# A change to a kernel

A Trainium2 kernel in raw Bass. Each change is traced through the code before it is run; then its result is given, and at the end why.

## The inputs

From the reference program:

~~~python
D_MODEL = 1024
BATCH = 1
SEQ = 256
DEPTH = 2
HEAD_DIM = 64
H_MLA = 8
H_MOBA = 8
MLA_WIDTH = H_MLA * HEAD_DIM
MOBA_WIDTH = H_MOBA * HEAD_DIM
D_MIX = MLA_WIDTH + MOBA_WIDTH
Q_LORA = 256
KV_LORA = 128
NOPE_DIM = 64
ROPE_DIM = 32
V_DIM = HEAD_DIM
QK_DIM = NOPE_DIM + ROPE_DIM
ROPE_THETA = 10000.0
MOBA_BLOCK = 256
MOBA_TOPK = 3
Q_BLOCK = 128
MOBA_Q_CHUNK = 64
N_BUCKETS = 32
REL_MAX_DIST = 4096
EPS = 1e-6
IN_SPLITS = (Q_LORA, KV_LORA, ROPE_DIM, MLA_WIDTH, MOBA_WIDTH, MOBA_WIDTH, MOBA_WIDTH, MOBA_WIDTH)
IN_OFFSETS = (Q_LORA,
              Q_LORA + KV_LORA,
              Q_LORA + KV_LORA + ROPE_DIM,
              Q_LORA + KV_LORA + ROPE_DIM + MLA_WIDTH,
              Q_LORA + KV_LORA + ROPE_DIM + MLA_WIDTH + MOBA_WIDTH,
              Q_LORA + KV_LORA + ROPE_DIM + MLA_WIDTH + 2 * MOBA_WIDTH,
              Q_LORA + KV_LORA + ROPE_DIM + MLA_WIDTH + 3 * MOBA_WIDTH)
GRID_W = 64
BLOCK = 128
NA_HEADS = 8
NA_ROW_K = 8
NA_COL_K = 16
def setup_inputs(seed=0):
    out = dict(first_inputs(seed))
    for name, value in second_inputs(seed + 1).items():
        if name != "x":
            out[name + "_2"] = value
    return out
def setup_inputs(seed=0):
    import zlib
    import numpy as np
    out = dict(_drawn_inputs(seed))
    spreads = {}
    factors = {'norm_g': 4.2,
     'b_ada': 2.977,
     'mla_q_norm_g': 8.0,
     'mla_kv_norm_g': 3.878,
     'mla_q_g': 8.0,
     'mla_k_g': 8.0,
     'moba_q_g': 8.0,
     'moba_k_g': 8.0,
     'sw_sink_2': 21.624,
     'ffn2_post_g_2': 9.765,
     'ffn1_pre_g_2': 6.285,
     'ffn1_post_g_2': 8.0,
     'mix_pre_g_2': 2.815,
     'diff_lambda_k1_2': 7.085,
     'diff_subln_g_2': 4.478,
     'b_gate_2': 5.745,
     'mix_post_g_2': 4.425}
    for name, (base, spread) in spreads.items():
        noise = np.random.default_rng([zlib.crc32(name.encode()), seed]).standard_normal(out[name].shape)
        drawn = base * np.exp(spread * noise) if base else spread * noise
        out[name] = __import__('jax').numpy.asarray(drawn.astype(out[name].dtype))
    for name, factor in factors.items():
        out[name] = (out[name] * factor).astype(out[name].dtype)
    return out
~~~

## The kernel

This version passes the check below. Parts that the changes do not touch are left out, as marked.

~~~python
from collections import deque
from contextlib import ExitStack
import numpy as np
import concourse.bass as bass
from concourse import mybir
F = mybir.dt.float32
R = mybir.dt.float32r
I32 = mybir.dt.int32
ALU = mybir.AluOpType
ACT = mybir.ActivationFunctionType
AX = mybir.AxisListType.X
DM = 1024
# ... lines 13 to 18 left out
AHEAD = 3
STAG = 3
# ... lines 21 to 59 left out
    def up(self, kind, *what):
        self.count[kind] = self.value[(kind, *what)] = self.count.get(kind, 0) + 1
        return self.sem(kind), 1
# ... lines 63 to 65 left out
    def at(self, kind, *what):
        return self.sem(kind), self.value[(kind, *what)] if self.known else 1
# ... lines 68 to 70 left out
    def then_inc(self, *a):
        return self
# ... lines 73 to 79 left out
    def wait_ge(self, sem, value):
        if self.seen.get(sem.name, 0) < value:
            self.seen[sem.name] = value
            self.e.wait_ge(sem, value)
# ... lines 84 to 129 left out
class Stream:
    def __init__(self, plan, ahead):
        self.plan, self.ahead, self.taken, self.next, self.freed = plan, ahead, 0, 0, 0
    def lead(self, n):
        self.next += n
        return range(self.next - n, self.next)
    def take(self):
# ... lines 137 to 139 left out
        while self.next < len(self.plan):
            split = self.plan[self.next][4]
# ... lines 142 to 146 left out
    def early(self, n):
        due = []
        while self.next < len(self.plan):
            split = self.plan[self.next][4]
# ... lines 151 to 155 left out
def groups(nk, n, head, tail):
    per = 1024 // n
    chunks = [(c0, min(per, nk - c0)) for c0 in range(0, nk, per)]
    tail = min(tail, len(chunks) - head)
# ... lines 160 to 173 left out
def build(nc, d, out, ctx):
# ... lines 175 to 177 left out
    up, at, landed = sig.up, sig.at, sig.landed
    banks = [ctx.enter_context(nc.psum_tensor(f"pb{i}", [128, 512], F))[:, :] for i in range(8)]
# ... lines 180 to 182 left out
    xt_h, xt_l = sb("xt_h", [128, 8, 256], R), sb("xt_l", [128, 8, 256], R)
# ... lines 184 to 190 left out
    b1 = ExitStack()
    th1 = [sb(f"th{i}", [128, 512], F, b1) for i in range(2)]
    z0 = sb("z0", [128, 2, 416], F, b1)
    mq = sb("mq", [128, 2, 768], F, b1)
    mkv = sb("mkv", [128, 2, 1024], F, b1)
    mk = sb("mk", [128, 2, 768], F, b1)
    qkv = sb("qkv", [128, 2, 1536], F, b1)
    sg = sb("sg", [128, 2, DM], F, b1)
    qt = sb("qt", [128, 8, 256], F, b1)
    kt = sb("kt", [128, 8, 256], F, b1)
    mbias = sb("mbias", [128, 8, 256], F, b1)
    ob = sb("ob", [128, 2, DM], F, b1)
    xc_h, xc_l = sb("xc_h", [128, 3, 256], R, b1), sb("xc_l", [128, 3, 256], R, b1)
    mod = sb("mod", [128, 2, 32], F, b1)
    pb1 = [sb(f"pb_{i}", [128, 512], F, b1) for i in range(3)]
    pt1 = [sb(f"pt_{i}", [128, 512], F, b1) for i in range(2)]
    acc = sb("acc", [128, DM], F, b1)
    rope = sb("rope", [128, 2, 64], F, b1)
    ang = sb("ang", [128, 8, 32], F, b1)
    posi = sb("posi", [128, 2], I32, b1)
    krg = sb("krg", [128, 2, 64], F, b1)
    dg = sb("dg", [128, 512], F, b1)
    relb = sb("relb", [32, 8], F, b1)
    cg, gp = sb("cg", [128, 8], F, b1), sb("gp", [128, 4], F, b1)
# ... lines 215 to 220 stand in the diff
    b2 = ExitStack()
    ctx.enter_context(b2)
    th2 = [sb(f"ti{i}", [128, 512], F, b2) for i in range(3)]
    ring = [sb(f"ring{i}", [128, DM], F, b2) for i in range(2)]
    few = sb("few", [128, 64], F, b2)
    lam, sk, rk = few[:, 0:4], few[:, 16:32], [few[:, 32 + 8 * i:40 + 8 * i] for i in range(2)]
    fx = ExitStack()
    big_h, big_l = sb("big_h", [128, 22, 256], R, fx), sb("big_l", [128, 22, 256], R, fx)
    sgt = [sb(f"sgt{i}", [128, 2, 512], F, fx) for i in range(2)]
    hid = [sb(f"hid{i}", [128, 2, 512], F, fx) for i in range(2)]
    yf = sb("yf", [128, 2, DM], F, fx)
# ... lines 232 to 248 left out
    XT, XC, BIG, XB = (xt_h, xt_l), (xc_h, xc_l), (big_h, big_l), (xb_h, xb_l)
# ... lines 250 to 268 left out
    def stat(n, *name):
        if name not in stat_of:
            stat_of[name] = stat_of.get("next", 0)
            stat_of["next"] = stat_of[name] + n
            assert stat_of["next"] <= NSTAT, stat_of["next"]
        return st[:, stat_of[name]:stat_of[name] + n]
# ... lines 275 to 338 left out
    def pe(e):
# ... lines 340 to 346 left out
        def tr(o, a):
            n = a.shape[0]
            return e.transpose(o, a, ident[0:n, 0:n])
# ... lines 350 to 354 left out
        def rot(*read_by):
            turn_no[0] += 1
            return open_bank(4 + (turn_no[0] - 1) % 3, read_by)
# ... lines 358 to 365 left out
        def gemm(g, x, k0, key, src, n0, n, by, head=1, tail=1, between=None, mid=None, roll=0):
            wv = src.rearrange("(c p) n -> p c n", p=128)
            nk = wv.shape[1]
            pair_no[0] += 1
            first_bank = 2 * ((pair_no[0] - 1) % 2)
            for gi, group in enumerate(groups(nk, n, head, tail)):
                taken = [take(wv[:, (c0 + roll) % nk:(c0 + roll) % nk + kk, n0:n0 + n], kk, n,
                              ("mm", g, 1) if c0 + kk == nk else None) for c0, kk in group]
                for t in range(2):
                    o = banks[first_bank + t][:, 0:n]
                    for (c0, kk), (c, hi, lo) in zip(group, taken):
                        for k in range(kk):
                            kx, final = k0 + c0 + k, c0 + k == nk - 1
                            xh, xl = (v[:, kx, t * 128:t * 128 + 128] for v in x)
                            if c0 + k == 0:
                                open_bank(first_bank + t, (by, g, t))
                            w.wait_ge(*at("xh", *key(t, kx)))
                            w.wait_ge(*at("hi", c))
                            mm(o, xh, hi[:, k, :], c0 + k == 0, False)
                            w.wait_ge(*at("lo", c))
                            mm(o, xh, lo[:, k, :], False, False)
                            w.wait_ge(*at("xl", *key(t, kx)))
                            last = mm(o, xl, hi[:, k, :], False, final)
                            if final:
                                last.then_inc(*up("mm", g, t))
                            elif t == 1 and k == kk - 1:
                                last.then_inc(*up("w", c))
                    if gi == 0 and t == 0 and between:
                        between()
                if mid and gi == 1:
                    mid()
                for _ in taken:
                    side.fill()
                    later.fill()
        def to_xt(s, src, nch, ready, by="xl"):
            for c in range(0, nch, 2):
                m = min(2, nch - c)
                if s == ("x", 0) and first_bank_of(c):
                    b = open_bank(first_bank_of(c), (by, s, c + m - 1))
                else:
                    b = rot(by, s, c + m - 1)
                for j in range(m):
                    for t in range(2):
                        for k in ready(c + j, t):
                            w.wait_ge(*at(*k))
                        last = tr(b[:, j * 256 + t * 128:j * 256 + t * 128 + 128], src(c + j, t))
                last.then_inc(*up("tr", s, c))
        def to_xt_rows(s, src, t, ready, m):
            for c in range(0, 8, m):
# ... lines 415 to 418 left out
                for j in range(m):
                    for k in ready(c + j):
                        w.wait_ge(*at(*k))
                    last = tr(b[:, j * 128:j * 128 + 128], src(c + j))
                last.then_inc(*up("tr", s, t, c))
        def turn_heads(s, src, nblk, width, ready):
            for j in range(0, nblk, 2):
                m = min(2, nblk - j)
                b = rot("qk", s, j)
                for i in range(m):
                    for t in range(2):
                        for k in ready(t):
                            w.wait_ge(*at(*k))
                        last = tr(b[0:width, i * 256 + t * 128:i * 256 + t * 128 + 128], src(j + i, t))
                last.then_inc(*up("tr", s, j))
        def attention(name, l, ready, vready):
            line = UNITS[name, l]
            a = (name, l)
            for k in range(NU + 3):
                if 2 <= k <= NU + 1:
# ... lines 439 to 448 left out
                    for j in range(nj):
                        for c in range(nk // 128):
                            last = tr(b[:, j * 256 + c * 128:j * 256 + c * 128 + 128],
                                      p[:, j * 256 + c * 128:j * 256 + c * 128 + 128])
                    last.then_inc(*up("pt", *a, u))
                if k < NU:
# ... lines 455 to 458 left out
                    for j, u in enumerate(line[k][1]):
                        last = mm(b[:, j * 256:j * 256 + u["nk"]], u["q"], u["k"], True, True)
                    last.then_inc(*up("sc", *a, k))
                if k >= 3:
# ... lines 463 to 470 left out
                    for j in range(1 if name == "diff" else 2):
                        u = pr[j]
                        for c in range(u["nk"] // 128):
                            last = mm(banks[7][:, u["o"] * u["dv"]:u["o"] * u["dv"] + u["dv"]],
                                      pt[:, j * 256 + c * 128:j * 256 + c * 128 + 128], u["v"](c), c == 0,
                                      c == u["nk"] // 128 - 1)
                    last.then_inc(*up("pv", *a, i))
# ... lines 478 to 495 left out
        def turn_row(l, j):
            if j >= 4:
                return
            b = rot("mod", l, j)
# ... lines 500 to 502 left out
            for f in range(4):
                last = mm(b[:, f:f + 1], a[:, f * 128:f * 128 + 128], ones_col, True, True)
            last.then_inc(*up("turn", l, j))
        pbuf = {}
        b = rot("ccol")
        w.wait_ge(*at("id"))
        w.wait_ge(*at("c"))
        tr(b[:, 0:8], rows[0:8, :]).then_inc(*up("ctr"))
        list(rows_of_ada(0, 0))
        b = rot("cols")
        w.wait_ge(*at("rows"))
        tr(b[:, 0:126], rows[0:126, :]).then_inc(*up("rtr"))
        turn_row(0, 0)
        turn_row(0, 1)
        list(rows_of_ada(0, 2))
# ... lines 518 to 535 stand in the diff
                w.wait_ge(*at("oh"))
                mm(b[0:8, :], relb[:, :], mq[0:32, 0, 0:512], True, True).then_inc(*up("relmm"))
            gemm(("qb", l), XT, 0, xkey, win, 928, 512, "eva")
            to_xt(("c", l), lambda c, t: z0[:, t, c * 128:c * 128 + 128], 3, lambda c, t: [("zn", l, t, 1)])
            gemm(("kb", l), XT, 0, xkey, win, 1440, 512, "eva")
            gemm(("vb", l), XT, 0, xkey, win, 1952, 512, "eva")
            side.drain()
            if l == 0:
                later.over(17)
            turn_heads(("mobaq", l), lambda j, t: qkv[:, t, j * 128:j * 128 + 128], 4, 128,
                       lambda t: [("nrm", "qb", l, t)])
            turn_heads(("mobak", l), lambda j, t: qkv[:, t, 512 + j * 128:512 + j * 128 + 128], 4, 128,
                       lambda t: [("nrm", "kb", l, t)])
            side.add(attention("moba", l, [("qk", ("mobaq", l), 2), ("qk", ("mobak", l), 2)],
                               [("eva", ("vb", l), 1)]), NU + 3)
            side.over(7)
            gemm(("q0", l), XC, 0, ckey, d["mla_w_uq"][l], 0, 512, "eva")
            gemm(("q1", l), XC, 0, ckey, d["mla_w_uq"][l], 512, 256, "eva")
            gemm(("kv0", l), XC, 2, ckey, d["mla_w_ukv"][l], 0, 512, "eva")
            gemm(("kv1", l), XC, 2, ckey, d["mla_w_ukv"][l], 512, 512, "eva")
# ... lines 556 to 606 left out
        def mixer(s, l):
            key = lambda t, kx: (s, t, kx)
            win = d["w_in_2"][l]
            turn_h(s, None, 0)
            for i, nm in enumerate(("qa", "ka", "va")):
                gemm((s, nm), XT, 0, key, win, i * 512, 512, "eva", head=1 if i else STAG,
                     between=None if i else lambda: turn_h(s, None, 1))
# ... lines 614 to 637 left out
            def branch(n, src, ready):
                def turn_o():
                    to_xt((s, "br", n), lambda c, t: src[:, t, c * 128:c * 128 + 128], 4, ready)
                for n0 in (0, 512):
                    gemm((s, "gate", n, n0), XT, 0, key, win, 3840 + n * DM + n0, 512, "evd",
                         mid=turn_o if n0 == 0 else None)
# ... lines 644 to 670 left out
        ps, pts = Ring(pb2), Ring(pt2)
# ... lines 672 to 679 left out
    def act(e):
        w = Waits(e)
        side, later = Side(), Side()
        stream = Stream(plan, AHEAD + 1)
# ... lines 684 to 686 left out
        def rot():
            turn_no[0] += 1
            return banks[4 + (turn_no[0] - 1) % 3]
        def ac_(o, a, func=ACT.Copy, **kw):
            return e.activation(o, a, func, **kw)
        def take():
            split(stream.take())
        def split(chunks):
            for c in chunks:
                src, kk, n, _, i, ada_ = plan[c]
                if ada_:
                    continue
                w.wait_ge(*at(f"raw{c % NRAW}", c))
                if i >= NW:
                    w.wait_ge(*at(*plan[split_at[i - NW]][3]))
                ac_(wh[i % NW][:, 0:kk * n], raw[c % NRAW][:, 0:kk * n]).then_inc(*up("hi", c))
# ... lines 703 to 712 left out
        def gemm(g, x, nk, n, evac, head=1, tail=1, between=None, mid=None, late=False):
            pair_no[0] += 1
            first_bank = 2 * ((pair_no[0] - 1) % 2)
            left = []
            gs = groups(nk, n, head, tail)
            for gi, group in enumerate(gs):
                for _ in group:
                    take()
                for t in range(2):
                    if any(c0 + kk == nk for c0, kk in group):
                        if late:
                            left.append(t)
                        else:
                            evac(g, t, banks[first_bank + t][:, 0:n])
                    if gi == 0 and t == 0 and between:
                        between()
                    if t == 0 and gi and len(group) > 1:
                        split(stream.early(len(group) - 1))
                stream.freed += len(group)
                if mid and gi == 1:
                    mid()
                for _ in group:
                    side.fill()
                    later.fill()
                for t in left:
                    evac(g, t, banks[first_bank + t][:, 0:n])
            last_read[id(x[0])] = ("mm", g, 1)
        def to(dst, kw=lambda t: {}):
            def f(g, t, ps):
                w.wait_ge(*at("mm", g, t))
                ac_(dst(t), ps, **kw(t)).then_inc(*up("eva", g, t))
            return f
        def old_read(x):
            if id(x[0]) in last_read:
                w.wait_ge(*at(*last_read[id(x[0])]))
        def to_xt(s, nch, x, c0, scale=1.0):
            for c in range(0, nch, 2):
                b = rot()
                w.wait_ge(*at("tr", s, c))
                old_read(x)
                ac_(x[0][:, c0 + c:c0 + c + 2, :], b.rearrange("p (c n) -> p c n", n=256),
                    scale=scale).then_inc(*up("xh", s, c + 1))
        def to_xt_rows(s, t, x, m, cscale=None, scale=1.0):
            for c in range(0, 8, m):
# ... lines 757 to 759 left out
                if cscale is None:
                    ac_(x[0][:, c:c + m, t * 128:t * 128 + 128], b.rearrange("p (c n) -> p c n", n=128),
                        scale=scale).then_inc(*up("xh", s, t, c + m - 1))
                else:
                    for j in range(m):
                        ac_(x[0][:, c + j, t * 128:t * 128 + 128], b[:, j * 128:j * 128 + 128],
                            scale=cscale(c + j)).then_inc(*up("xh", s, t, c + j))
        def turn_heads(s, nblk, dst, width, old=None, scale=1.0):
            for j in range(0, nblk, 2):
# ... lines 769 to 773 left out
                ac_(dst[0:width, j:j + m, :], b[0:width, 0:m * 256].rearrange("p (c n) -> p c n", n=256),
                    scale=scale).then_inc(*up("qk", s, j))
        def attention(name, l, sinks=False):
# ... lines 777 to 779 left out
            for k in range(NU + 3):
# ... lines 781 to 791 left out
                if k < NU:
# ... lines 793 to 795 left out
                    for j, u in enumerate(pr):
# ... lines 797 to 799 left out
                        ac_(s, s, ACT.Exp, scale=-1.0, bias=m,
                            accum_out=sums[t][:, u["si"]:u["si"] + 1]).then_inc(*up("exp", *a, k, j))
                        if sinks:
                            w.wait_ge(*at("sink"))
                            ac_(stat(1, "es", k, j), u["sink"], ACT.Exp, scale=-1.0,
                                bias=m).then_inc(*up("es", *a, k, j))
                if name == "diff" and k >= 3 and (k - 3) % 4 == 3:
# ... lines 807 to 809 left out
                    for hh in range(4):
                        ac_(v[:, hh * 128:hh * 128 + 128], O[:, t, hh * 128:hh * 128 + 128], ACT.Square,
                            accum_out=stat(4, "dfss", l, t)[:, hh:hh + 1]).then_inc(*up("dfsq", l, t, hh))
# ... lines 813 to 826 left out
        def squares(what, src, n, ready):
# ... lines 828 to 830 left out
            ac_(v[:, 0:n], src, ACT.Square).then_inc(*up("sq", *what))
# ... lines 832 to 839 left out
        ac_(stat(8, "c_t"), cols[:, 0:8], ACT.Tanh, scale=0.5).then_inc(*up("ctanh"))
# ... lines 841 to 844 left out
        stream.lead(16)
        rot()
        turn_row(0, 0)
        turn_row(0, 1)
        def rows_squares(l, m, ready):
            for t in range(2):
                w.wait_ge(*at(*ready(t)))
                old_read(XT)
                ac_(xn[:, t, m:m + 512], h[:, t, m:m + 512], ACT.Square,
                    accum_out=stat(1, "rn", l, t, m)).then_inc(*up("rsq", l, t, m))
        def rows_scale(l, t):
            w.wait_ge(*at("rs", "rn", l, t))
            ac_(xn[:, t, :], h[:, t, :], scale=stat(1, "rs", "rn", l, t)).then_inc(*up("xn", l, t))
        for m in (0, 512):
            rows_squares(0, m, lambda t: ("x",))
        rows_scale(0, 0)
# ... lines 861 to 870 stand in the diff
                turn_row(0, 3)
                split(stream.lead(1))
            def turned(c):
                b = x_banks[c // 2]
                w.wait_ge(*at("tr", ("x", l), c))
                w.wait_ge(*at("ac", l, c // 4))
                for j in range(2):
                    if (c + j) in lower_read:
                        w.wait_ge(*at(*lower_read[c + j]))
                    ac_(xtmp[2 + j], b[:, 256 * j:256 * j + 256], ACT.Identity, scale=ac[l][:, c + j:c + j + 1],
                        bias=mod[:, l, c + j:c + j + 1]).then_inc(*up("xma", ("x", l), c + j))
                    yield
            def upper(c):
                w.wait_ge(*at("xm" if c % 4 < 2 else "xma", ("x", l), c))
# ... lines 885 to 907 stand in the diff
                    w.wait_ge(*at("eva", ("z", l), t))
                    ac_(v[:, 0:a1 - a0], z0[:, t, a0:a1], ACT.Square, accum_out=stat(1, "ss", nm, l, t)).then_inc(
                        *up("sq", nm, l, t))
            if l == 0:
                b = rot()
                w.wait_ge(*at("relmm"))
                ac_(mk[0:8, 0, 0:512], b[0:8, :], scale=8.0).then_inc(*up("relb8"))
            gemm(("qb", l), XT, 8, 512, to(lambda t: qkv[:, t, 0:512]))
            for c in range(0, 3, 2):
                m = min(2, 3 - c)
                b = rot()
                w.wait_ge(*at("tr", ("c", l), c))
                old_read(XC)
                for j in range(m):
                    ac_(xc_h[:, c + j, :], b[:, j * 256:j * 256 + 256],
                        scale=col("mla_q_norm_g", 2 * l + c + j) if c + j < 2 else col("mla_kv_norm_g", l)
                        ).then_inc(*up("xh", ("c", l), c + j))
            for t in range(2):
                squares(("qb", l, t), qkv[:, t, 0:512], 512, [("eva", ("qb", l), t)])
            gemm(("kb", l), XT, 8, 512, to(lambda t: qkv[:, t, 512:1024]))
            for t in range(2):
                squares(("kb", l, t), qkv[:, t, 512:1024], 512, [("eva", ("kb", l), t)])
            if l == 0:
                for at_, which, sign in ((0, 0, 1.0), (16, 0, 1.0), (32, 1, -1.0), (48, 1, 1.0)):
                    w.wait_ge(*at("angle", which))
                    ac_(rope[:, :, at_:at_ + 16], ang[:, 5 + which, :].rearrange("p (t f) -> p t f", t=2), ACT.Sin,
                        scale=sign).then_inc(*up("sin", at_))
# ... lines 935 to 947 left out
            def prep():
# ... lines 949 to 953 left out
                for t in range(2):
                    v = temp(("ss", "mk", l, t))
                    w.wait_ge(*at("eva", ("kv1", l), t))
                    ac_(heads(v[:, :], 64), heads(mkv[:, t, :], 128)[:, :, 0:64], ACT.Square).then_inc(
                        *up("sq", "mk", l, t))
                    ac_(krg[:, t, 32:64], z0[:, t, 384:416], ACT.Square,
                        accum_out=stat(1, "ssr", l, t)).then_inc(*up("krsq", l, t))
# ... lines 961 to 966 left out
            def silu(g, t, ps):
                v = temp(("evd", g, t))
                w.wait_ge(*at("mm", g, t))
                ac_(v[:, :], ps, ACT.Tanh, scale=0.5).then_inc(*up("tanh", g, t))
            gemm(("gmla", l), XT, 8, 512, silu)
            side.drain()
            turn_heads(("mlaq", l), 8, qt, 96, old=("od", "moba", l, 1))
            turn_heads(("mlak", l), 8, kt, 96, old=("od", "moba", l, 1), scale=gp[0:96, 2 * l + 1:2 * l + 2])
            side.add(attention("mla", l), NU + 3)
            side.over(4)
            gemm(("gmoba", l), XT, 8, 512, silu)
            pair_no[0] += 1
            later.drain(0 if l else 8)
# ... lines 980 to 986 stand in the diff
            def first_half():
# ... lines 988 to 995 stand in the diff
        H = [[("hn", ("b1", 1), t, 512)] for t in range(2)]
        def turn_h(s, g, l, t):
            to_xt_rows(s, t, XT, 2, cscale=lambda c: col(g, 8 * l + c))
        def norm_stats(s):
            for t in range(2):
                for n in range(2):
                    v = temp(("nsq", s, t, n))
                    for k in H[t]:
                        w.wait_ge(*at(*k))
                    ac_(v[:, :], h[:, t, n * 512:n * 512 + 512], ACT.Square,
                        accum_out=stat(2, "pre", s, t)[:, n:n + 1]).then_inc(*up("nsq", s, t, n))
        def post(g, t, ps):
# ... lines 1008 to 1010 left out
            ac_(v[:, :], ps, ACT.Square, accum_out=stat(4, "post", s)[:, 2 * t + n0 // 512:2 * t + n0 // 512 + 1]
                ).then_inc(*up("psq", s, t, n0))
        def nothing(g, t, ps):
            pass
        def ffn(s, l, pre):
# ... lines 1016 to 1018 left out
            def between():
                turn_h(s, pre, l, 1)
                norm_stats(s)
            def ev_gate(g, t, ps):
# ... lines 1023 to 1026 left out
                ac_(v[:, 0:n], ps, ACT.Tanh, scale=keep[:, 2 + t:3 + t]).then_inc(*up("tanh", g, t))
# ... lines 1028 to 1042 left out
        def mixer(s, l):
# ... lines 1044 to 1046 left out
            def between():
                turn_h(s, "mix_pre_g_2", l, 1)
                norm_stats(s)
            def scaled(*dst, old=None):
                def f(g, t, ps):
# ... lines 1052 to 1056 left out
                    to_, from_ = dst[-1]
                    ac_(to_(t), from_(ps), scale=keep[:, t:t + 1]).then_inc(*up("eva", g, t))
# ... lines 1059 to 1061 left out
            for i, nm in enumerate(("qa", "ka", "va")):
                gemm((s, nm), XT, 8, 512, scaled((lambda t, i=i: A[:, t, i * 512:i * 512 + 512], as_is)),
                     head=1 if i else STAG, between=None if i else between)
# ... lines 1065 to 1150 left out
    def dve(e):
        w = Waits(e)
        side, later = Side(), Side()
        stream = Stream(plan, AHEAD)
# ... lines 1155 to 1157 left out
        def rot():
            turn_no[0] += 1
            return banks[4 + (turn_no[0] - 1) % 3]
        def ts(o, a, s1, s2, op0, op1):
            return e.tensor_scalar(o, a, s1, s2, op0) if op1 is None else e.tensor_scalar(o, a, s1, s2, op0, op1)
        def stt(o, a, s, b, op0, op1):
            return e.scalar_tensor_tensor(out=o, in0=a, scalar=s, in1=b, op0=op0, op1=op1)
        def tt(o, a, b, op):
            return e.tensor_tensor(o, a, b, op)
# ... lines 1167 to 1171 left out
        def split(chunks):
            for c in chunks:
                src, kk, n, _, i, ada_ = plan[c]
                if ada_:
                    weigh(c)
                    continue
                w.wait_ge(*at("hi", c))
                if i >= NW:
                    w.wait_ge(*at(*plan[split_at[i - NW]][3]))
                w.wait_ge(*at(f"raw{c % NRAW}", c))
                tt(wl[i % NW][:, 0:kk * n], raw[c % NRAW][:, 0:kk * n], wh[i % NW][:, 0:kk * n].bitcast(F),
                   ALU.subtract).then_inc(*up("lo", c))
# ... lines 1184 to 1211 left out
        def gemm(g, x, nk, n, evac, head=1, tail=1, between=None, mid=None, late=False):
            pair_no[0] += 1
            first_bank = 2 * ((pair_no[0] - 1) % 2)
            left = []
            for gi, group in enumerate(groups(nk, n, head, tail)):
                for _ in group:
                    take()
                for t in range(2):
                    if any(c0 + kk == nk for c0, kk in group):
                        if late:
                            left.append(t)
                        else:
                            evac(g, t, banks[first_bank + t][:, 0:n])
                    if gi == 0 and t == 0 and between:
                        between()
                    if t == 0 and gi and len(group) > 1:
                        split(stream.early(len(group) - 1))
                stream.freed += len(group)
                if mid and gi == 1:
                    mid()
                for _ in group:
                    side.fill()
                    later.fill()
                for t in left:
                    evac(g, t, banks[first_bank + t][:, 0:n])
            last_read[id(x[0])] = ("mm", g, 1)
        def nothing(g, t, ps):
            pass
        def old_read(x):
            if id(x[0]) in last_read:
                w.wait_ge(*at(*last_read[id(x[0])]))
        def to_xt(s, nch, x, c0, scale=1.0):
            for c in range(0, nch, 2):
                b = rot()
                w.wait_ge(*at("xh", s, c + 1))
                old_read(x)
                stt(x[1][:, c0 + c:c0 + c + 2, :], b.rearrange("p (c n) -> p c n", n=256), scale,
                    x[0][:, c0 + c:c0 + c + 2, :].bitcast(F), ALU.mult, ALU.subtract).then_inc(*up("xl", s, c + 1))
# ... lines 1250 to 1266 left out
        def var(n, width, name, ready):
# ... lines 1268 to 1275 left out
        def attention(name, l, o_dst, bready=(), tails=None):
# ... lines 1277 to 1279 left out
            for k in range(NU + 3):
                if 1 <= k <= NU:
# ... lines 1282 to 1289 left out
                    if name == "diff":
# ... lines 1291 to 1299 left out
                        stt(pb[:, 0:256], pb[:, 256:512], f, pb[:, 0:256], ALU.mult, ALU.add).then_inc(
# ... lines 1301 to 1329 left out
        def by_sums(dst, key):
            def f(t, ps, sums):
# ... lines 1332 to 1336 left out
                tt(heads(dst(t), 64), heads(ps, 64), over_heads(rec, 8, 64), ALU.mult).then_inc(*up("od", *key, t))
# ... lines 1338 to 1348 left out
        def turn_row(l, j):
            if j >= 4:
                return
            b = rot()
# ... lines 1353 to 1355 left out
            tt(mod[:, l, j * 4:j * 4 + 4], b[:, 0:4], cols[:, at_:at_ + 4], ALU.add).then_inc(*up("mod", l, j))
        b = rot()
        w.wait_ge(*at("ctr"))
        e.tensor_copy(cols[:, 0:8], b[:, 0:8]).then_inc(*up("ccol"))
        w.wait_ge(*at("ctanh"))
        stt(stat(8, "c_s"), stat(8, "c_t"), 1.0, cols[:, 0:8], ALU.add, ALU.mult).then_inc(*up("cs"))
        w.wait_ge(*at("cs"))
        ts(stat(8, "c_silu"), stat(8, "c_s"), 0.5, None, ALU.mult, None).then_inc(*up("csil"))
        w.wait_ge(*at("csil"))
        def rows_half(l):
            for t in range(2):
                w.wait_ge(*at("rsq", l, t, 0))
                ts(stat(1, "rh", l, t), stat(1, "rn", l, t, 0), 1.0 / DM, EPS, ALU.mult, ALU.add).then_inc(
# ... lines 1369 to 1378 stand in the diff
        e.tensor_copy(cols[:, 8:126], b[:, 8:126]).then_inc(*up("cols"))
        split(stream.lead(3))
        turn_row(0, 0)
        turn_row(0, 1)
        rows_half(0)
        rows_var(0)
        split(stream.lead(5))
        angi = ang[:, 4, :].bitcast(I32)
# ... lines 1387 to 1390 left out
        def reduce_angle(which):
# ... lines 1392 to 1394 left out
            ts(a1, a0, 1.0 / two_pi, shift, ALU.mult, ALU.add).then_inc(*up("an", which, 0))
# ... lines 1396 to 1400 left out
            stt(a2, a1, -p1, a0, ALU.mult, ALU.add).then_inc(*up("an", which, 3))
            w.wait_ge(*at("an", which, 3))
            stt(a3, a1, -p2, a2, ALU.mult, ALU.add).then_inc(*up("an", which, 4))
            w.wait_ge(*at("an", which, 4))
            stt(a2, a1, -p3, a3, ALU.mult, ALU.add).then_inc(*up("an", which, 5))
            w.wait_ge(*at("an", which, 5))
            ts(a3, a2, 2.0 * shift * np.pi, float(np.float32(3.1415925)), ALU.add, ALU.min).then_inc(
                *up("an", which, 6))
            w.wait_ge(*at("an", which, 6))
            ts(ang[:, 5 + which, :], a3, float(np.float32(-3.1415925)), None, ALU.max, None).then_inc(
                *up("angle", which))
        def rope1(v, nh, t, key):
# ... lines 1413 to 1417 left out
            tt(r3[:, :, 0:16], v[:, :, 16:32], same_heads(rope[:, t, 32:48], nh), ALU.mult)
            tt(r3[:, :, 16:32], v[:, :, 0:16], same_heads(rope[:, t, 48:64], nh), ALU.mult).then_inc(
                *up("rope_a", *key))
            w.wait_ge(*at("rope_a", *key))
            tt(v, v, same_heads(rope[:, t, 0:32], nh), ALU.mult).then_inc(*up("rope_b", *key))
            w.wait_ge(*at("rope_b", *key))
            tt(v, v, r3, ALU.add).then_inc(*up("rope", *key))
        ps, p_read = Ring(pb1), {}
        for l in range(NL):
            g8 = cols[:, row_of["norm_g"] + l * 8:row_of["norm_g"] + l * 8 + 8]
            def affine(half):
                m = slice(4 * half, 4 * half + 4)
                w.wait_ge(*at("cols"))
                w.wait_ge(*at("mod", l, 2 + half))
                stt(ac[l][:, m], mod[:, l, 8 + 4 * half:12 + 4 * half], 1.0, g8[:, m], ALU.add, ALU.mult).then_inc(
                    *up("ac", l, half))
            def lower(c):
# ... lines 1435 to 1480 stand in the diff
                    turn_of_temp(("sq", "zk", l, t))
                for t in range(2):
                    var(1, 256, ("zq", l, t), ("sq", "zq", l, t))
                    var(1, 128, ("zk", l, t), ("sq", "zk", l, t))
                yield
                for t in range(2):
                    for i, (nm, a0, a1) in enumerate((("zq", 0, 256), ("zk", 256, 384))):
                        w.wait_ge(*at("rs", nm, l, t))
                        ts(z0[:, t, a0:a1], z0[:, t, a0:a1], stat(1, "rs", nm, l, t), None, ALU.mult, None).then_inc(
                            *up("zn", l, t, i))
                yield
                if l == 0:
# ... lines 1493 to 1496 left out
                    for t in range(2):
                        ts(ang[:, 0, t * 16:t * 16 + 16], cst[:, C_INV:C_INV + 16], stat(2, "pos")[:, t:t + 1], None,
# ... lines 1499 to 1503 left out
            def lower_latents():
                for c in range(0, 3, 2):
                    w.wait_ge(*at("xh", ("c", l), c + min(2, 3 - c) - 1))
                    old_read(XC)
                    for j in range(min(2, 3 - c)):
                        stt(xc_l[:, c + j, :], c_banks[c // 2][:, j * 256:j * 256 + 256],
                            col("mla_q_norm_g", 2 * l + c + j) if c + j < 2 else col("mla_kv_norm_g", l),
                            xc_h[:, c + j, :].bitcast(F), ALU.mult, ALU.subtract).then_inc(*up("xl", ("c", l), c + j))
                yield
            def norm_steps(nm, off):
# ... lines 1514 to 1517 left out
                for t in range(2):
                    s3 = heads(qkv[:, t, off:off + 512], 64)
                    w.wait_ge(*at("rs", nm, l, t))
                    tt(s3, s3, over_heads(stat(8, "rs", nm, l, t), 8, 64), ALU.mult).then_inc(*up("nrm", nm, l, t))
# ... lines 1522 to 1526 left out
            def bias_table():
                if l == 0:
                    w.wait_ge(*at("cg"))
                    tt(gp[:, :], cg[:, 0:8:2], cg[:, 1:8:2], ALU.mult).then_inc(*up("gp"))
                    w.wait_ge(*at("gv"))
                    tt(mbias[:, :, :], gv[:, :, ::-1], same_heads(caus, 8), ALU.add).then_inc(*up("mbias"))
# ... lines 1533 to 1559 left out
            def prep():
                for t in range(2):
# ... lines 1562 to 1570 left out
                    tt(qr, qr, same_heads(bvec("mla_q_g", l)[:, 64:96], 8), ALU.mult).then_inc(*up("qg", l, t))
                    w.wait_ge(*at("qg", l, t))
                    rope1(qr, 8, t, ("q", l, t))
                    w.wait_ge(*at("rs", "mq", l, t))
# ... lines 1575 to 1577 left out
                for t in range(2):
# ... lines 1579 to 1588 left out
                    tt(krg[:, t, 0:32], kr, bvec("mla_k_g", l)[:, 64:96], ALU.mult).then_inc(*up("kg", l, t))
# ... lines 1590 to 1592 left out
                for t in range(2):
                    kv = heads(mk[:, t, :], 96)
                    r = stat(8, "rs", "mk", l, t)
                    w.wait_ge(*at("rs", "mk", l, t))
# ... lines 1597 to 1599 left out
                    tt(kv[:, :, 64:96], same_heads(krg[:, t, 0:32], 8), over_heads(r, 8, 32), ALU.mult).then_inc(
# ... lines 1601 to 1604 left out
            def silu(g, t, ps):
# ... lines 1606 to 1608 left out
                stt(sg[:, t, off:off + 512], v[:, :], 1.0, ps, ALU.add, ALU.mult).then_inc(*up("evd", g, t))
                if off and t:
                    for r in range(2):
# ... lines 1612 to 1614 left out
                        stt(o, o, 0.5, sg[:, r, 512:1024], ALU.mult, ALU.mult).then_inc(*up("sgo", l, r))
# ... lines 1616 to 1628 left out
            for t in range(2):
                w.wait_ge(*at("od", "mla", l, t))
                w.wait_ge(*at("evd", ("gmla", l), t))
                o = ob[:, t, 0:512]
                stt(o, o, 0.5, sg[:, t, 0:512], ALU.mult, ALU.mult).then_inc(*up("sgo0", l, t))
            to_xt(("o", 1, l), 4, XT, 0)
            for j2 in range(2):
                v = gate[:, j2 * 512:j2 * 512 + 512]
                w.wait_ge(*at("turn", l, 4 + j2))
                w.wait_ge(*at("bgate", l))
# ... lines 1639 to 1644 stand in the diff
                tt(v[:, :], ps, gate[:, n0:n0 + 512], ALU.mult).then_inc(*up("evd", g, t))
                w.wait_ge(*at("evd", g, t))
                tt(h[:, t, n0:n0 + 512], h[:, t, n0:n0 + 512], v[:, :], ALU.add).then_inc(
                    *up("hn", ("b1", l), t, n0))
            def second_heads():
                to_xt(("o", 0, l), 4, XT, 4)
            def first_half():
                if l == 0:
# ... lines 1653 to 1658 stand in the diff
        rkeep, bring = Ring(rk), Ring((0, 1))
        H = [[("hn", ("b1", 1), t, 512)] for t in range(2)]
        def turn_h(s, g, l, t):
            to_xt_rows(s, t, XT, 2, cscale=lambda c: col(g, 8 * l + c))
            if t == 0 and second_rows:
                second_rows.popleft()()
        def norm_stats(s, keep):
            for t in range(2):
                for n in range(2):
# ... lines 1668 to 1670 left out
                tt(stat(1, "pre_s", s, t), ss[:, 0:1], ss[:, 1:2], ALU.add).then_inc(*up("nsum", s, t))
                w.wait_ge(*at("nsum", s, t))
                ts(stat(1, "var", "pre", s, t), stat(1, "pre_s", s, t), 1.0 / DM, EPS, ALU.mult, ALU.add).then_inc(
                    *up("var", "pre", s, t))
            for t in range(2):
                r = stat(1, "rs", "pre", s, t)
                w.wait_ge(*at("rs", "pre", s, t))
                ts(keep[:, t:t + 1], r, 1.0, None, ALU.mult, None)
                ts(keep[:, 2 + t:3 + t], r, 0.5, None, ALU.mult, None)
                stt(keep[:, 4 + t:5 + t], r, 0.5, r, ALU.mult, ALU.mult).then_inc(*up("keep", s, t))
        def bcast():
            return bring.get()
        def post_norm(s, y, i, factor):
            scale = 1.0 / (DM * factor * factor)
            def f(gm, t, ps):
# ... lines 1686 to 1691 left out
                tt(y[:, t, n0:n0 + 512], ps, ring[i][:, n0:n0 + 512], ALU.mult).then_inc(*up("evd", gm, t))
# ... lines 1693 to 1697 left out
                stt(stat(1, "var", "post", s, t), ss[:, k:k + 1], scale, stat(1, "pm", s, t), ALU.mult,
                    ALU.add).then_inc(*up("var", "post", s, t))
                def add():
                    w.wait_ge(*at("rs", "post", s, t))
                    w.wait_ge(*at("evd", gm, t))
                    for m0 in (0, 512):
                        v = h[:, t, m0:m0 + 512]
                        stt(v, y[:, t, m0:m0 + 512], stat(1, "rs", "post", s, t), v, ALU.mult, ALU.add).then_inc(
# ... lines 1706 to 1712 left out
        def ffn(s, l, pre):
# ... lines 1714 to 1716 left out
            def between():
                turn_h(s, pre, l, 1)
                norm_stats(s, keep)
            def ev_gate(g, t, ps):
# ... lines 1721 to 1723 left out
                stt(sgt[g[2] % 2][:, t, 0:n], v[:, 0:n], 1.0, ps, ALU.add, ALU.mult).then_inc(*up("evd", g, t))
# ... lines 1725 to 1782 left out
        def mixer(s, l):
# ... lines 1784 to 1786 left out
            def between():
# ... lines 1788 to 1905 left out
            e.tensor_tensor(stat(n, "rs", *name), v, halves.to_broadcast([128, n]) if n > 1 else halves,
                            ALU.pow).then_inc(*up("rs", *name))
# ... lines 1908 to 1959 left out
        before = ("b1", 1)
# ... lines 1961 to 2051 left out
~~~

## The check

Each version is built for the chip and then run in the instruction-level simulator with its race detector on. The run must end, and the outputs must be finite and agree with the reference within bounds. A version can fail by a data race, a semaphore race, a deadlock, NaN or inf, wrong values, a read of memory that it has not written, or a refusal by the build. The simulator fills memory that was never written with NaN and refuses most reads of bytes that still belong to an earlier tile.

## Change 1, to the kernel above

~~~diff
--- before.py
+++ after.py
@@ -215,6 +215,8 @@
     ac = [sb(f"ac{l}", [128, 8], F, b1) for l in range(NL)]
     gate = mk[:, :, :].rearrange("p a b -> p (a b)")[:, 0:DM]
     xtmp = [dg[:, 0:256], dg[:, 256:512], z0[:, 0, 0:256], z0[:, 1, 0:256]]
+    z0f, q1 = z0[:, :, :].rearrange("p t n -> p (t n)"), qkv[:, 1, 0:DM]
+    xrow = [(dg[:, :], z0f[:, 0:512]), (q1[:, 0:512], q1[:, 512:DM])]
     xn = ob
     gv = sg[:, :, :].rearrange("p t (h u) -> p (t h) u", u=256)
     b1.close()
@@ -518,18 +520,27 @@
         ps, pts = Ring(pb1), Ring(pt1)
         for l in range(NL):
             win = d["w_in"][l]
-            to_xt(("x", l), lambda c, t: xn[:, t, c * 128:c * 128 + 128], 8,
-                  lambda c, t: [("xnv" if l > t else "xn", l, t)], by="xh")
-            if l == 0:
+            def turn_rows(t):
+                for c0 in (0, 4):
+                    b = rot("xh", ("x", l), t, c0 + 3)
+                    w.wait_ge(*at("xn" if c0 else "xnv", l, t))
+                    for c in range(c0, c0 + 4):
+                        last = tr(b[:, (c - c0) * 128:(c - c0) * 128 + 128], xn[:, t, c * 128:c * 128 + 128])
+                    last.then_inc(*up("tr", ("x", l), t, c0))
+            if l:
+                turn_rows(0)
+            else:
+                to_xt(("x", l), lambda c, t: xn[:, t, c * 128:c * 128 + 128], 8, lambda c, t: [("xn", l, t)], by="xh")
                 turn_row(0, 2)
                 turn_row(0, 3)
             def xkey(t, kx):
-                return ("x", l), kx
+                return (("x", l), t, kx | 1) if l else (("x", l), kx)
             def ckey(t, kx):
                 return ("c", l), kx
             later.add(ada(side_tiles[l]), 10 * len(side_tiles[l]))
             later.over(26 if l else 54)
-            gemm(("z", l), XT, 0, xkey, win, 0, 416, "eva")
+            gemm(("z", l), XT, 0, xkey, win, 0, 416, "eva", head=STAG if l else 1,
+                 between=(lambda: turn_rows(1)) if l else None)
             if l == 0:
                 b = rot("relb8")
                 w.wait_ge(*at("rel"))
@@ -861,10 +872,28 @@
         rows_scale(0, 1)
         ps, pts, pt_read = Ring(pb1), Ring(pt1), {}
         for l in range(NL):
+            def turned_row(t):
+                v, own = xrow[t]
+                rot()
+                b = rot()
+                def upper_row(c):
+                    w.wait_ge(*at("xma" if c >= 4 else "xm", ("x", l), t, c + 1))
+                    old_read(XT)
+                    from_ = (own if c >= 4 else v)[:, c % 4 * 128:c % 4 * 128 + 256]
+                    ac_(xt_h[:, c:c + 2, t * 128:t * 128 + 128], from_.rearrange("p (c n) -> p c n", n=128)).then_inc(
+                        *up("xh", ("x", l), t, c + 1))
+                w.wait_ge(*at("tr", ("x", l), t, 4))
+                w.wait_ge(*at("ac", l, 1))
+                w.wait_ge(*at("xl", ("x", 0), 7))
+                for c in range(4, 8):
+                    ac_(own[:, (c - 4) * 128:(c - 4) * 128 + 128], b[:, (c - 4) * 128:(c - 4) * 128 + 128], ACT.Identity,
+                        scale=ac[l][:, c:c + 1], bias=mod[:, l, c:c + 1]).then_inc(*up("xma", ("x", l), t, c))
+                    if c in (4, 5):
+                        upper_row(2 * (c - 4))
+                upper_row(4)
+                upper_row(6)
             if l:
-                rows_squares(l, 512, lambda t: ("hn", ("b1", 0), t, 512))
-                rows_scale(l, 1)
-                x_banks = [rot() for c in range(0, 8, 2)]
+                turned_row(0)
             else:
                 x_banks = [banks[first_bank_of(c)] if first_bank_of(c) else rot() for c in range(0, 8, 2)]
                 turn_row(0, 2)
@@ -885,23 +914,21 @@
                 old_read(XT)
                 ac_(xt_h[:, c, :], xtmp[c % 4]).then_inc(*up("xh", ("x", l), c))
             lower_read = {c: ("xl", ("x", l), c - 4) for c in (6, 7)}
-            if l:
-                lower_read |= {c: ("xl", ("x", 0), c + 4) for c in (2, 3)}
-            for c in (2, 6):
+            for c in () if l else (2, 6):
                 part = turned(c)
                 next(part)
                 upper(c - 2)
                 next(part)
                 upper(c - 1)
-                if l == 0:
-                    split(stream.lead(1 if c == 2 else 2))
+                split(stream.lead(1 if c == 2 else 2))
                 upper(c)
                 upper(c + 1)
-                if l == 0 and c == 2:
+                if c == 2:
                     split(stream.lead(2))
             later.add(ada(side_tiles[l]), 10 * len(side_tiles[l]))
             later.over(26 if l else 54)
-            gemm(("z", l), XT, 8, 416, to(lambda t: z0[:, t, :]))
+            gemm(("z", l), XT, 8, 416, to(lambda t: z0[:, t, :]), head=STAG if l else 1,
+                 between=(lambda: turned_row(1)) if l else None)
             for t in range(2):
                 for nm, a0, a1 in (("zq", 0, 256), ("zk", 256, 384)):
                     v = temp(("sq", nm, l, t))
@@ -980,7 +1007,15 @@
             side.drain()
             later.over(7)
             to_xt(("o", 1, l), 4, XT, 0)
-            def temp_only(g, t, ps):
+            def row_tail(t):
+                w.wait_ge(*at("hn", ("b1", 0), t, 512))
+                ac_(xn[:, t, 512:DM], h[:, t, 512:DM], ACT.Square, accum_out=stat(1, "rn", 1, t, 512)).then_inc(
+                    *up("rsq", 1, t, 512))
+                w.wait_ge(*at("rs", "rn", 1, t))
+                ac_(xn[:, t, 512:DM], h[:, t, 512:DM], scale=stat(1, "rs", "rn", 1, t)).then_inc(*up("xn", 1, t))
+            def out_temp(g, t, ps):
+                if l == 0 and g[2] and t:
+                    row_tail(0)
                 turn_of_temp(("hn", ("b1", l), t, g[2]))
             def second_heads():
                 to_xt(("o", 0, l), 4, XT, 4)
@@ -988,8 +1023,10 @@
                 if l == 0:
                     rows_squares(1, 0, lambda t: ("hn", ("b1", 0), t, 0))
             for n0 in (0, 512):
-                gemm(("out", l, n0), XT, 8, 512, temp_only, tail=STAG if n0 else 1, mid=first_half if n0 else second_heads)
+                gemm(("out", l, n0), XT, 8, 512, out_temp, tail=STAG if n0 else 1, mid=first_half if n0 else second_heads)
             later.drain()
+            if l == 0:
+                row_tail(1)
         temps[:] = [Ring(th2), {}]
         ps, pts, pt_read = Ring(pb2), Ring(pt2), {}
         rkeep = Ring(rk)
@@ -1369,10 +1406,17 @@
                     *up("rh", l, t))
         def rows_var(l):
             for t in range(2):
-                w.wait_ge(*at("rsq", l, t, 512))
-                w.wait_ge(*at("rh", l, t))
-                stt(stat(1, "rv", l, t), stat(1, "rn", l, t, 512), 1.0 / DM, stat(1, "rh", l, t), ALU.mult,
-                    ALU.add).then_inc(*up("var", "rn", l, t))
+                row_var(l, t)
+        def row_var(l, t):
+            w.wait_ge(*at("rsq", l, t, 512))
+            w.wait_ge(*at("rh", l, t))
+            stt(stat(1, "rv", l, t), stat(1, "rn", l, t, 512), 1.0 / DM, stat(1, "rh", l, t), ALU.mult,
+                ALU.add).then_inc(*up("var", "rn", l, t))
+        def row_tail(t):
+            row_var(1, t)
+            w.wait_ge(*at("rs", "rn", 1, t))
+            ts(xn[:, t, 0:512], h[:, t, 0:512], stat(1, "rs", "rn", 1, t), None, ALU.mult, None).then_inc(
+                *up("xnv", 1, t))
         split(stream.lead(8))
         b = rot()
         w.wait_ge(*at("rtr"))
@@ -1435,46 +1479,58 @@
                 w.wait_ge(*at("xh", ("x", l), c))
                 old_read(XT)
                 tt(xt_l[:, c, :], xtmp[c % 4], xt_h[:, c, :].bitcast(F), ALU.subtract).then_inc(*up("xl", ("x", l), c))
+            def turned_row(t):
+                v, other = xrow[t]
+                b = rot()
+                rot()
+                w.wait_ge(*at("tr", ("x", l), t, 0))
+                w.wait_ge(*at("ac", l, 0))
+                w.wait_ge(*at("xl", ("x", 0), 7))
+                for c in range(4):
+                    ts(v[:, c * 128:c * 128 + 128], b[:, c * 128:c * 128 + 128], ac[l][:, c:c + 1], mod[:, l, c:c + 1],
+                       ALU.mult, ALU.add).then_inc(*up("xm", ("x", l), t, c))
+                for c in range(0, 8, 2):
+                    w.wait_ge(*at("xh", ("x", l), t, c + 1))
+                    old_read(XT)
+                    from_ = (other if c >= 4 else v)[:, c % 4 * 128:c % 4 * 128 + 256]
+                    hi = xt_h[:, c:c + 2, t * 128:t * 128 + 128]
+                    tt(xt_l[:, c:c + 2, t * 128:t * 128 + 128], from_.rearrange("p (c n) -> p c n", n=128), hi.bitcast(F),
+                       ALU.subtract).then_inc(*up("xl", ("x", l), t, c + 1))
             if l:
                 affine(0)
                 affine(1)
-                rows_var(l)
-                w.wait_ge(*at("rs", "rn", l, 0))
-                ts(xn[:, 0, :], h[:, 0, :], stat(1, "rs", "rn", l, 0), None, ALU.mult, None).then_inc(
-                    *up("xnv", l, 0))
-                x_banks = [rot() for c in range(0, 8, 2)]
+                turned_row(0)
             else:
                 x_banks = [banks[first_bank_of(c)] if first_bank_of(c) else rot() for c in range(0, 8, 2)]
                 split(stream.lead(1))
                 turn_row(0, 2)
                 affine(0)
-            for c in (0, 4):
+            for c in () if l else (0, 4):
                 b = x_banks[c // 2]
                 w.wait_ge(*at("tr", ("x", l), c))
                 w.wait_ge(*at("ac", l, c // 4))
                 for j in range(2):
-                    if c or l:
-                        w.wait_ge(*at("xl", ("x", l if c else 0), j if c else 4 + j))
+                    if c:
+                        w.wait_ge(*at("xl", ("x", l), j))
                     ts(xtmp[j], b[:, 256 * j:256 * j + 256], ac[l][:, c + j:c + j + 1], mod[:, l, c + j:c + j + 1],
                        ALU.mult, ALU.add).then_inc(*up("xm", ("x", l), c + j))
-                if l == 0 and c == 0:
+                if c == 0:
                     turn_row(0, 3)
                     affine(1)
                 lower(c)
                 lower(c + 1)
-                if l == 0:
-                    split(stream.lead(1 if c == 0 else 2))
+                split(stream.lead(1 if c == 0 else 2))
                 if c:
                     lower(6)
                     lower(7)
                 else:
                     lower(2)
                     lower(3)
-                    if l == 0:
-                        split(stream.lead(2))
+                    split(stream.lead(2))
             later.add(ada(side_tiles[l]), 10 * len(side_tiles[l]))
             later.over(26 if l else 54)
-            gemm(("z", l), XT, 8, 416, nothing)
+            gemm(("z", l), XT, 8, 416, nothing, head=STAG if l else 1,
+                 between=(lambda: turned_row(1)) if l else None)
             def z_steps():
                 for t in range(2):
                     turn_of_temp(("sq", "zq", l, t))
@@ -1639,6 +1695,8 @@
                 tt(v, banks[first_bank + j2], v, ALU.add).then_inc(*up("gate", l, j2))
             def out_(g, t, ps):
                 n0 = g[2]
+                if l == 0 and n0 and t:
+                    row_tail(0)
                 v = temp(("hn", ("b1", l), t, n0))
                 w.wait_ge(*at("mm", g, t))
                 w.wait_ge(*at("gate", l, 1))
@@ -1653,6 +1711,8 @@
                     rows_half(1)
             for n0 in (0, 512):
                 gemm(("out", l, n0), XT, 8, 512, out_, tail=STAG if n0 else 1, mid=first_half if n0 else second_heads)
+            if l == 0:
+                row_tail(1)
             later.drain()
         temps[:] = [Ring(th2), {}]
         ps, p_read = Ring(pb2), {}
~~~

### Trace

1. Hunks in order.
 - Setup: `z0f`, `q1` and `xrow` are views of `dg`, `z0` and `qkv[:, 1, 0:1024]`; no new space.
 - PE: `turn_rows(t)` replaces `to_xt` for layer 1, with two `rot` banks per row. `xkey` becomes `(("x",1), t, kx|1)`. The z gemm gets `head=STAG` and `between`.
 - ACT, start of a layer: `turned_row`, signalling "xma" and "xh". The old loop stays for l = 0 only.
 - ACT, end of layer 0: `row_tail` and `out_temp`, touching `xn[:, t, 512:]` and signalling "rsq" and "xn".
 - DVE, statistics: `row_var` and `row_tail`, signalling "var" and "xnv".
 - DVE, start of a layer: `turned_row`, signalling "xm" and "xl".
 - DVE, end of layer 0: `out_` calls `row_tail(0)`, and `row_tail(1)` follows the two out gemms.

2. Views. `z0` is [128, 2, 416], so the flat row has 832 elements and `z0f[:, 0:512]` fits. `qkv[:, 1, 0:DM]` takes 1024 of 1536, cut into two 512 halves. The c offsets reach 3·128+128 = 512. Shapes agree.

3. Are the rotating banks kept in step? PE takes two turns per row: first c0=0, then c0=4. DVE does `b = rot()` and then `rot()`, so it reads the first. ACT does `rot()` and then `b = rot()`, so it reads the second. Row 1 is taken inside `between`, at gi=0, t=0, on all three engines. Four turns are used in total, as with the four removed `rot()` calls. The step counts match.

4. Can PE reopen a bank while it is being read? The first bank's reader mark is "xh" (t, 3). ACT's `upper_row(2)` waits for "xm" (t, 3) before raising it, and "xm" 3 is DVE's last read of that bank. The second bank's mark is "xh" (t, 7), raised after "xma" 7, which is ACT's own last read. The two engines read different banks, so the Trainium skill's PSUM page on collisions in one bank and quadrant is respected here.

5. Are the scratch rows overwritten too early? For row 0 ACT writes `z0f[:, 0:512]`, and DVE reads it for "xl" (0, 5) and (0, 7). The z evacuation writes `z0[:, t, :]` only after "mm" z t. PE issues those matmuls after waiting for `at("xl", *key(t, kx))` with kx up to 7, so both DVE reads precede. For row 1 the scratch is `qkv[:, 1, 0:1024]`; the qb and kb evacuations follow the z matmuls, which waited for "xl" (1, 7). These close. The wait `at("xl", ("x", 0), 7)` covers the layer 0 reads of `xtmp`.

6. Does the z gemm feed itself? n = 416 gives `per` = 2, so nk = 8 makes four chunks. With head 3 the first group covers kx 0 to 5. PE issues t=0 and then `turn_rows(1)`. ACT and DVE take three chunks and then run `turned_row(1)`. Of the turned rows, PE's t=0 needs only row 0's "xh" and "xl", which both engines finish before entering the gemm. `turn_rows(1)` needs "xn" and "xnv" of row 1, from the end of layer 0. No cycle is visible; the slot limits inside `take` are left out.

7. `xn` halves. PE's c0=0 reads columns 0 to 511 and waits for "xnv", DVE's `ts` write. c0=4 reads 512 to 1023 and waits for "xn", ACT's write. `rows_squares(1, 0)` also writes columns 0 to 511 as scratch on ACT; DVE's overwrite waits for "rs", which follows "var", then "rh", then "rsq" (1, t, 0). The data order is sound if each of these signals can be raised.

8. Can "rh" be raised in time? In DVE's `out_`, with l = 0, g[2] = 512 and t = 1, `row_tail(0)` runs first. It calls `row_var(1, 0)`, which does `w.wait_ge(*at("rsq", l, t, 512))` and `w.wait_ge(*at("rh", l, t))`. "rh" (1, 0) is raised only by `rows_half(1)`, on DVE itself, inside `first_half`. `first_half` is the `mid` of the same gemm, so its place against the t=1 evacuation decides.

9. The groups of that gemm: n = 512 gives `per` = 2 and chunks at 0, 2, 4, 6. The call has head 1 and `tail=STAG` = 3, and `tail = min(tail, len(chunks) - head)` = min(3, 3) = 3. Head 1 plus tail 3 uses all four chunks, so the groups are [chunk 0] and [chunks 2, 4, 6]. The body that forms the list is left out, but these counts leave nothing for a middle group. The branch `if t == 0 and gi and len(group) > 1` agrees that a later group can be long.

10. DVE's trip. At gi = 0, no chunk ends at nk, so no evacuation occurs, and `mid` is not called. At gi = 1, chunk 6 ends at 8: `evac` runs for t=0 and then for t=1, both inside `for t in range(2)`. Only after that loop stands `if mid and gi == 1: mid()`. `late` is False. Thus `row_tail(0)` in `out_` at t = 1 precedes `rows_half(1)` on DVE's queue.

11. Semaphore count. "rh" rises to 1 and 2 for layer 0. Layer 1, t = 0 has value 3. DVE waits for 3 while the increment to 3 stands later in its own stream. The Trainium skill's PSUM page describes the VectorE queue as strict FIFO, so nothing behind the wait runs.

12. Could ACT relieve it? ACT's `out_temp` at t = 1 runs `row_tail(0)`: it waits for "hn" ("b1", 0), 0, 512, which DVE raised at t = 0. It raises "rsq" (1, 0, 512) and then waits for "rs" "rn" (1, 0). That needs "var" from DVE's `row_var`. ACT's own `rows_squares(1, 0)` is also in `mid`, after this wait, so even "rsq" (1, 0, 0), which `rows_half(1)` needs, is not issued. Both engines are stuck before `mid`. In the version before, `rows_var(1)` ran at the start of layer 1, after `mid`, so the same group shape was harmless.

13. Remaining place: `row_tail(1)` after the gemm stands behind `mid` on both engines, so its "rh" and "rsq" would have been issued. It is not reached.

14. Weighing: the new scratch rows and bank turns close. The moved statistics place a wait for "rh" (1, 0) before the only instruction that raises it, on the same in-order engine and on every schedule. The one reservation is the unprinted list construction in `groups`. The forecast is a hang near the end of layer 0.

Verdict before the run: it deadlocks (chance of passing: 14 in 100).

### Result

The version deadlocked.

~~~text
DeadlockException: Deadlock detected!
simulate(): machine quiescent with 35 timeline(s) still parked — deadlock:
  core 0 I-10006: parked on SemWait { wait: SyncWait { sync_type: semaphore, id: 140, ant_name: Some("s_xnv"), wait_mode: sem_ge_imm, wait_value: Some(1), wait_reg: None }, receive_overhead_ns: 29 }
  core 0 I-1985: parked on SemWait { wait: SyncWait { sync_type: semaphore, id: 149, ant_name: Some("s_rs"), wait_mode: sem_ge_imm, wait_value: Some(15), wait_reg: None }, receive_overhead_ns: 8 }
  core 0 I-256: parked on SemWait { wait: SyncWait { sync_type: semaphore, id: 105, ant_name: Some("s_acc"), wait_mode: sem_ge_imm, wait_value: Some(43), wait_reg: None }, receive_overhead_ns: 0 }
[cut]
~~~

## Trying a fix

Steps 8 to 12 of the trace found this fault. ACT parks on "s_rs" 15, which likely belongs to `row_tail(0)`; PE parks on "s_xnv" 1, raised there by DVE. `first_half` must precede the last group's evacuations on both engines, and `between` at group 0 keeps the STAG grouping.

~~~diff
--- before.py
+++ after.py
@@ -1024,5 +1024,6 @@
                     rows_squares(1, 0, lambda t: ("hn", ("b1", 0), t, 0))
             for n0 in (0, 512):
-                gemm(("out", l, n0), XT, 8, 512, out_temp, tail=STAG if n0 else 1, mid=first_half if n0 else second_heads)
+                gemm(("out", l, n0), XT, 8, 512, out_temp, tail=STAG if n0 else 1,
+                     between=first_half if n0 else None, mid=None if n0 else second_heads)
             later.drain()
             if l == 0:
@@ -1711,5 +1712,6 @@
                     rows_half(1)
             for n0 in (0, 512):
-                gemm(("out", l, n0), XT, 8, 512, out_, tail=STAG if n0 else 1, mid=first_half if n0 else second_heads)
+                gemm(("out", l, n0), XT, 8, 512, out_, tail=STAG if n0 else 1,
+                     between=first_half if n0 else None, mid=None if n0 else second_heads)
             if l == 0:
                 row_tail(1)
~~~

In `between`, ACT's `rows_squares(1, 0)` needs only the first out gemm's "hn", already raised in DVE's order, and DVE's `rows_half(1)` needs only those squares. Both precede `row_tail(0)`. `old_read(XT)` still names the first out gemm, so the scratch write into `xn` stays ordered. Bank turns and space are unchanged. The risk is the unprinted order of the "rs" work against the `later` steps, some of which still follow `row_tail(0)`. A pass is likelier than not. Chance of passing: 76 in 100.

The patched version passed the check.

The run confirms that the deadlock is gone and that the "rs" order against `later` holds in the simulator; the patched version was not run on a chip. The patch cures the fault and keeps the whole change. "must precede the last group's evacuations" is too strong: `if l == 0 and n0 and t:` needs it before t = 1, so a call ahead of `row_tail(0)` would serve too. "needs only" omits `old_read(XT)`, a wait for the first out gemm's last matmul, which stands earlier in PE's stream. The printed messages name neither an engine nor the wait for "rh"; DVE's place follows from the code.

## Why change 1 failed

A wait on an in-order queue cannot be met by an instruction behind it on that queue, nor by an instruction of another engine that stands behind a wait that depends on it. This follows from the code's order and the Trainium skill's PSUM page, which calls these queues strict FIFO, so a chip would hang too (not run). Before the change the evacuation callbacks of this gemm, `temp_only` and `out_`, did not wait for a statistic of layer 1, so the late `mid` was harmless.

The trace in hindsight. The forecast was right, and by the real cause. Steps 8 to 12 decided it, and they hold.

Step 9 rested on the unprinted list in `groups`; the deadlock and the passing move to `between` bear out its reading. Step 6 left the limits in `take` open; the patched version keeps the same z gemm and scratch rows, so these do not deadlock or race in the simulator. That settles nothing about a chip.

To carry over. When a statistic's wait moves into a gemm's evacuation callback, compare its place with every instruction that the signal depends on, on the same queue and on the queues of the other engines in the chain. A larger tail group can put both evacuations ahead of `mid`.
